# A change to a kernel

A Trainium2 kernel in raw Bass. Each change is traced through the code before it is run; then its result is given, and at the end why.

## The inputs

From the reference program:

~~~python
D_MODEL = 1024
BATCH = 1
SEQ = 512
DEPTH = 1
HEAD_DIM = 64
MOBA_HEADS = D_MODEL // (2 * HEAD_DIM)
DIFF_HEADS = D_MODEL // (4 * HEAD_DIM)
MOBA_WIDTH = MOBA_HEADS * HEAD_DIM
DIFF_QK_WIDTH = DIFF_HEADS * 2 * HEAD_DIM
DIFF_V_DIM = 2 * HEAD_DIM
DIFF_WIDTH = DIFF_HEADS * DIFF_V_DIM
MIX_WIDTH = MOBA_WIDTH + DIFF_WIDTH
IN_PROJ_WIDTH = 3 * MOBA_WIDTH + 2 * DIFF_QK_WIDTH + DIFF_WIDTH
MOBA_BLOCK = 256
MOBA_TOPK = 3
MOBA_QCHUNK = 32
DENSE_QBLOCK = 128
FFN_HIDDEN = ((8 * D_MODEL + 3 * 256 - 1) // (3 * 256)) * 256
ROPE_THETA = 10000.0
RMS_EPS = 1e-6
kernel_name = "hymba_moba_diffattn_swiglu"
_drawn_inputs = setup_inputs
def setup_inputs(seed: int = 0) -> dict:
    key = jax.random.key(seed)
    ks = jax.random.split(key, 17)
    f32 = jnp.float32
    def nrm(k, shape, scale):
        return jax.random.normal(k, shape, f32) * scale
    def gain(k, shape):
        return 1.0 + 0.02 * jax.random.normal(k, shape, f32)
    L = DEPTH
    return {
        "x": jax.random.normal(ks[0], (BATCH, SEQ, D_MODEL), f32),
        "attn_norm": gain(ks[1], (L, D_MODEL)),
        "w_in": nrm(ks[2], (L, D_MODEL, IN_PROJ_WIDTH), D_MODEL ** -0.5),
        "moba_q_norm": gain(ks[3], (L, HEAD_DIM)),
        "moba_k_norm": gain(ks[4], (L, HEAD_DIM)),
        "diff_q_norm": gain(ks[5], (L, HEAD_DIM)),
        "diff_k_norm": gain(ks[6], (L, HEAD_DIM)),
        "lambda_q1": nrm(ks[7], (L, HEAD_DIM), 0.1),
        "lambda_k1": nrm(ks[8], (L, HEAD_DIM), 0.1),
        "lambda_q2": nrm(ks[9], (L, HEAD_DIM), 0.1),
        "lambda_k2": nrm(ks[10], (L, HEAD_DIM), 0.1),
        "diff_subln": gain(ks[11], (L, DIFF_V_DIM)),
        "w_out": nrm(ks[12], (L, MIX_WIDTH, D_MODEL), MIX_WIDTH ** -0.5),
        "ffn_norm": gain(ks[13], (L, D_MODEL)),
        "w_gate": nrm(ks[14], (L, D_MODEL, FFN_HIDDEN), D_MODEL ** -0.5),
        "w_up": nrm(ks[15], (L, D_MODEL, FFN_HIDDEN), D_MODEL ** -0.5),
        "w_down": nrm(ks[16], (L, FFN_HIDDEN, D_MODEL), FFN_HIDDEN ** -0.5),
    }
def setup_inputs(seed=0):
    import zlib
    import numpy as np
    out = dict(_drawn_inputs(seed))
    spreads = {}
    factors = {'attn_norm': 2.757,
     'moba_q_norm': 8.0,
     'moba_k_norm': 8.0,
     'diff_q_norm': 4.857,
     'diff_k_norm': 4.754,
     'lambda_k1': 2.926,
     'lambda_q2': 7.528,
     'lambda_k2': 8.0,
     'diff_subln': 4.741,
     'ffn_norm': 4.152}
    for name, (base, spread) in spreads.items():
        noise = np.random.default_rng([zlib.crc32(name.encode()), seed]).standard_normal(out[name].shape)
        drawn = base * np.exp(spread * noise) if base else spread * noise
        out[name] = __import__('jax').numpy.asarray(drawn.astype(out[name].dtype))
    for name, factor in factors.items():
        out[name] = (out[name] * factor).astype(out[name].dtype)
    return out
~~~

## The kernel

This version passes the check below. Parts that the changes do not touch are left out, as marked.

~~~python
from contextlib import ExitStack
import concourse.bass as bass
from concourse import mybir
ALU = mybir.AluOpType
ACT = mybir.ActivationFunctionType
AX = mybir.AxisListType
F32 = mybir.dt.float32
F32R = mybir.dt.float32r
U32 = mybir.dt.uint32
P = 128
SEQ = 512
D = 1024
# ... lines 13 to 16 left out
TT = SEQ // P
KT = D // P
PAIRS = 8
MOBA_PAIRS = 4
FT = FFN // P
LAMBDA_INIT = 0.8 - 0.6 * 1.0
Q_GAIN, K_GAIN = KT, KT + PAIRS
RSQRT_OPS = 9
# ... lines 25 to 33 stand in the diff
G_OUT = 3 * PAIRS
G_FFN = G_OUT + KT
G_DOWN = G_FFN + 2 * FT
TILES = G_DOWN + FT
UNITS = FT // 2
HALF = SEQ // 2
KTH = KT // 2
SLOTS = 4
# ... lines 42 to 54 left out
PLACE = {q: n for n, q in enumerate(ORDER)}
PRODUCTS = len(ORDER)
AGAIN = SLOTS
FIRST = ((4, 0, 0), (4, 1, 1), (5, 0, 2), (5, 1, 3), (2, 0, 0), (2, 1, 1), (3, 0, 2), (3, 1, 3))
SUM_ORDER = [(u, n) for u in range(1, UNITS) for n in (1, 2, 3, 4)]
SUM_AT = {s: n + 1 for n, s in enumerate(SUM_ORDER)}
# ... lines 61 to 65 left out
HOMES = {("B11", c): c for c in range(CHUNKS)} | {("B21", c): 6 + c for c in range(CHUNKS)} | {
    ("B22", c): (12, 13, 6, 7, 8, 9)[c] for c in range(CHUNKS)}
SUM_HALF = UNITS // 2 + 1
def step_at(q, c):
    return DOWN.index(q) * CHUNKS + c
def chunk_pairs(c):
# ... lines 72 to 78 stand in the diff
            n = 4
            for s in shape[1:]:
                n *= s
            if at is None:
                at = cursor[0]
                cursor[0] += n
            return nc.alloc_sbuf_tensor_at(name, shape, dt, offset=at), at
        def sem(name):
            return ctx.enter_context(nc.semaphore(name))
        X, _ = place("residual", [P, TT, D], F32)
        RAW, _ = place("w_raw", [P, 4, D], F32)
        WH, at_wh = place("w_hi", [P, 4, D], F32R)
        WL, at_wl = place("w_lo", [P, 4, D], F32R)
        ident, _ = place("ident", [P, P], F32)
        mask, _ = place("mask", [P, P], F32)
        cosT, at_cos = place("cos", [P, SEQ], F32)
        sinT, _ = place("sin", [P, SEQ], F32)
        small, _ = place("small", [P, 256], F32)
        QG, at_tmp = place("q_gained", [P, SEQ], F32)
        QR, _ = place("q_rotated", [P, SEQ], F32)
        QS, _ = place("q_roped", [P, SEQ], F32)
        KG, _ = place("k_gained", [P, SEQ], F32)
# ... lines 101 to 106 stand in the diff
        G0, _ = place("gate_first", [P, SEQ], F32, at_tmp + 3 * 2048)
        T1, _ = place("w_sum_1", [P, D], F32, at_tmp + 4 * 2048)
        U1, _ = place("up_second", [P, SEQ], F32, at_tmp + 6 * 2048)
        WO, _ = place("w_out_parts", [P, 2, D], F32R, at_tmp)
        KB = 1024
        SHIFT = 320
        H1, r0 = place("h_parts", [P, KT, 2, SEQ], F32R)
        MIX, r1 = place("mixed_parts", [P, KT, 2, SEQ], F32R)
        SC, _ = place("h2_sum_parts", [P, 5, 2, KTH, HALF], F32R, r0 + SHIFT)
        LATE = [place(f"down_raw_{n}", [P, D], F32, r0 + (4 * n if n < 5 else 34) * KB)[0] for n in range(6)]
        SN, _ = place("hidden_sums", [P, UNITS, HALF], F32, r0 + 22 * KB)
        RAW1, _ = place("w_raw_odd", [P, 4, D], F32, r0 + 40 * KB + SHIFT)
        G1, _ = place("gate_second", [P, SEQ], F32, r0 + 56 * KB + SHIFT)
        U0, _ = place("up_first", [P, SEQ], F32, r0 + 58 * KB + SHIFT)
        V2B, _ = place("q16_kept_1", [P, SEQ], F32, r0 + 60 * KB + SHIFT)
        HID, _ = place("hidden", [P, FT, SEQ], F32, r0 + 62 * KB + SHIFT)
        A1, _ = place("h2_first_parts", [P, 2, KT, HALF], F32R, r0 + 106 * KB + SHIFT)
        AR, _ = place("hidden_parts", [P, SLOTS, 2, SEQ], F32R, r0 + 106 * KB + 512)
        T2, _ = place("w_sum_2", [P, D], F32, at_cos)
        V2 = (V2A, V2B)
        r2 = r1 + 32 * KB
        VF, _ = place("v_turned", [P, TT, P], F32, r2)
        QF, _ = place("q_ready", [P, SEQ], F32, r2 + 8 * KB)
        KF, _ = place("k_ready", [P, SEQ], F32, r2 + 10 * KB)
        SQQ, _ = place("q_squared", [P, SEQ], F32, r2 + 16 * KB)
        SQK, _ = place("k_squared", [P, SEQ], F32, r2 + 18 * KB)
        MSR, _ = place("mean_square_rows", [P, SEQ], F32, r2 + 2 * KB)
        KBC, _ = place("k_rstd_spread", [P, TT, 2, HEAD], F32, r2 + 20 * KB)
        ON, _ = place("o_normed", [P, TT, P], F32, r2 + 22 * KB)
        LAM0, _ = place("lambda_in", [P, 4 * HEAD], F32, r2 + 22 * KB)
        HN2, _ = place("h2_normed", [P, TT, D], F32, r2)
        JUNK2, _ = place("squares2", [P, D], F32, r2 + 16 * KB)
        G2, _ = place("ffn_gain", [P, D], F32, r2 + 20 * KB)
        r3 = r2 + 24 * KB
        H2R, _ = place("h2_by_dim", [P, KT, SEQ], F32, r3)
# ... lines 142 to 152 stand in the diff
        RQ = small[:, 96:104]
        SUM = small[:, 104:112]
        RS = small[:, 112:120]
        MX = small[:, 120:128]
        NB = small[:, 128:136]
        SS = small[:, 136:140]
        SO = small[:, 140:144]
        LP = small[:, 144:148]
        MLAM = small[:, 148:149]
        SUBG = small[:, 149:150]
        NL = small[:, 152:156]
        S2 = small[:, 156:160]
        EX = small[:, 160:176]
        EO = small[:, 176:180]
        XR = small[:, 180:184]
# ... lines 168 to 174 stand in the diff
        raw_in = [sem(f"raw_in{s}") for s in range(4)]
        raw1_in = [sem(f"raw_odd_in{s}") for s in range(4)]
        sums_w = sem("w_sums_ready")
        c_hi = sem("product_hi_ready")
        c_lo = sem("product_lo_ready")
# ... lines 180 to 190 left out
        w_hi = sem("w_hi_ready")
        w_lo = sem("w_lo_ready")
# ... lines 193 to 195 left out
        x_newton = sem("x_newton_step")
        qk_newton = sem("qk_newton_step")
        o_newton = sem("o_newton_step")
        h2_newton = sem("h2_newton_step")
        ex_ready = sem("eps_scaled")
# ... lines 201 to 207 stand in the diff
        lam_exp = sem("lambda_exps")
        lam_step = sem("lambda_step")
        lam_s = sem("lambda_ready")
        q_ev = sem("q_evacuated")
        k_ev = sem("k_evacuated")
# ... lines 213 to 247 left out
        tb_added = [sem(f"down_sum_added{c}") for c in range(CHUNKS)]
        t3_added = [sem(f"down_raw_added{c}") for c in range(CHUNKS)]
        s1_s, s2_s_, s3_s, s4_s = (sem(f"hidden_sum_{n}") for n in (1, 2, 3, 4))
        x11a_s, x12a_s, x22a_s = sem("p1_added"), sem("p16_taken"), sem("p5_added")
        x21a_s = sem("p167_added")
# ... lines 253 to 258 stand in the diff
            if moba:
                return t * 8 + (2 * qt + a + 1)
            return t * 4 + (4 * MOBA_PAIRS + qt + 1)
        def turned_at(qt, moba):
            return 3 * P if moba and qt == 0 else 0
        def maps(moba):
            return range(2) if moba else range(1)
        def unit_raw(u, role):
            return (RAW, RAW1)[u % 2][:, ROLES.index(role)]
        def unit_raw_wait(engine, u, role):
# ... lines 269 to 271 left out
            else:
                engine.wait_ge(raw_in[n], 16 * (LOADS_BEFORE[n] + u // 2 + 1))
# ... lines 274 to 320 left out
        def _(sp):
            def load(g, slot, back):
                if back:
                    sp.wait_ge(w_lo, g - (back - 1))
                sp.dma_start(RAW[:, slot], wt[g]).then_inc(raw_in[slot], 16)
            def rotate(dst, src, evac, pool, done, p):
                sp.wait_ge(evac, p * 2 + 2)
                if from_(p, 1):
# ... lines 329 to 340 stand in the diff
            sp.dma_start(LAM0[:], lams).then_inc(misc_in, 16)
            def pair_loads(p):
                load(p * 3 + 3, 0, 3)
                rotate(QR, QG, q_ev, q_step, q_rot, p)
                load(p * 3 + 4, 1, 3)
                rotate(KR, KG, k_ev, k_step, k_rot, p)
                load(p * 3 + 5, 2, 3)
            pair_loads(0)
            with sp.Fori(1, PAIRS) as p:
                pair_loads(p)
            load(RING3, 3, 0)
            for g in range(RING3 + 1, G_FFN):
                load(g, g % 4, 4)
            def unit_load(u, role):
                n = ROLES.index(role)
                if u == 0:
                    sp.wait_ge(w_lo, G_FFN - 3 + n)
                elif u == 1:
                    sp.wait_ge(wo_s, 2 * TT)
                else:
                    last = {"B11": "Q1", "B21": "Q4", "B12": "Q7", "B22": "Q3"}[role] if u > 2 else role
                    sp.wait_ge(c_lo, PLACE[last, u - 2] + 1)
                    if role == "B11" and u > 2:
                        sp.wait_ge(sums_w, SUM_AT[u - 2, 1])
                g = G_FFN + 4 * u + (role in ("B12", "B22"))
                k = (role in ("B21", "B22")) * KTH * P
                sp.dma_start(unit_raw(u, role).rearrange("p (f n) -> p f n", f=2),
                             wt[g:g + 3:2, :, k:k + KTH * P].rearrange("f p n -> p f n")).then_inc(
                                 (raw_in, raw1_in)[u % 2][n], 16)
            def down_load(role, c):
                home = HOMES[role, c]
                if tenant(home, role) == 2:
                    sp.wait_ge(c_lo, PRODUCTS + step_at("P2", home - 6) + 1)
                elif home < 8:
                    u = UNITS - 2 + home // 4
                    last = ("Q1", "Q4", "Q7", "Q3")[home % 4]
                    sp.wait_ge(c_lo, PLACE[last, u] + 1)
                    if home % 4 == 0:
                        sp.wait_ge(sums_w, SUM_AT[u, 1])
                else:
                    sp.wait_ge(c_used, done(PRODUCTS - 1))
                sp.dma_start(down_raw(role, c).rearrange("p (f n) -> p f n", n=SEQ),
                             down_rows(role, c)).then_inc(down_raw_sem(role, c), 16)
            for u in range(UNITS):
                for role in ROLES:
                    unit_load(u, role)
                if u == 0:
                    sp.wait_ge(o_turn, PAIRS - MOBA_PAIRS)
                    sp.dma_start(G2[:], gain2).then_inc(gain2_in, 16)
# ... lines 390 to 392 left out
            for n, (tt, half, added) in enumerate(((0, 0, 1), (1, 0, 1), (0, 1, 2), (1, 1, 2), (2, 1, 3), (3, 1, 3),
                                                   (2, 0, 4), (3, 0, 5))):
                sp.wait_ge(y_add, added)
                sp.dma_start(out[tt, :, half * SEQ:(half + 1) * SEQ],
                             X[:, tt, half * SEQ:(half + 1) * SEQ]).then_inc(stored, 16)
            sp.wait_ge(stored, 16 * 2 * TT)
# ... lines 399 to 415 left out
        def _(act):
            def split_hi(slot, loads):
                act.wait_ge(raw_in[slot], loads * 16)
                nc.scalar.activation(WH[:, slot], RAW[:, slot], ACT.Copy).then_inc(w_hi, 1)
            def project_hi(p, j):
                if from_(p, 1) or j >= 3:
                    act.wait_ge(w_used, p * 3 + (j - 2))
                split_hi(j % 3, p + (j // 3 + 1))
            def out_hi(g):
                if g == RING3:
                    act.wait_ge(raw_in[3], 16)
                    act.wait_ge(q_step, 3 * PAIRS)
                    act.wait_ge(k_step, 3 * PAIRS)
                    nc.scalar.activation(WO[:, 0], RAW[:, 3], ACT.Copy).then_inc(w_hi, 1)
                else:
                    k = 2 * (g - RING3 - 1)
                    act.wait_ge(raw_in[g % 4], 16 * LOADS_BEFORE[g % 4])
                    act.wait_ge(w_used, G_OUT)
                    nc.scalar.activation(H1[:, k:k + 2, 0], RAW[:, g % 4].rearrange("p (k n) -> p k n", k=2),
                                         ACT.Copy).then_inc(w_hi, 1)
            def product_hi(n):
# ... lines 437 to 447 left out
                nc.scalar.activation(WH[:, n % SLOTS], product_source(n), ACT.Copy).then_inc(c_hi, 1)
            def evacuate(p, j, bank, SQ, G, ev, col, evs, o_used):
# ... lines 450 to 457 left out
                nc.scalar.activation(G[:], ps[:, bank], ACT.Copy, scale=VEC[:, bass.ds(p + col, 1)]).then_inc(ev, 1)
            def q_evac(p, o_used):
                evacuate(p, 0, 0, SQQ, QG, q_ev, Q_GAIN, q_step, o_used)
            def k_evac(p, o_used):
                evacuate(p, 1, 1, SQK, KG, k_ev, K_GAIN, k_step, o_used)
            def v_evac(p):
# ... lines 464 to 466 left out
                nc.scalar.activation(VT[:], ps[:, 0], ACT.Copy).then_inc(v_ev, 1)
            def mean_square_copy(p):
                act.wait_ge(msr_s, p + 1)
                if from_(p, 1):
                    act.wait_ge(ms_s, p)
                rows = HEAD + 2
                nc.scalar.activation(MSR[0:rows], ps[0:rows, 7], ACT.Copy).then_inc(msr_ev, 1)
            def exps(t, v, moba):
                act.wait_ge(nb_s, t * NV + (v + 1))
                for qt in VISITS[v]:
                    W = (qt + 1) * P
# ... lines 478 to 488 left out
            def pt_copy(t, qt, moba):
                for a in maps(moba):
# ... lines 491 to 494 left out
                    nc.scalar.activation(PT[:, a, 0:qt + 1, qt * P:(qt + 1) * P],
                                         ps[:, bank, at:at + (qt + 1) * P].rearrange("p (k q) -> p k q", q=P),
                                         ACT.Copy).then_inc(pt_ev, 1)
            def o_squares(t):
                act.wait_ge(pv_s, t + 1)
                act.wait_ge(ms_s, min(t + 2, PAIRS) if isinstance(t, int) else t + 2)
                for qt in range(TT):
                    qs = slice(qt * P, (qt + 1) * P)
                    ins = nc.scalar.activation(SQQ[:, qs], ps[:, 6, qs], ACT.Square, accum_out=SO[:, qt:qt + 1])
                ins.then_inc(o_sq, 1)
            def mix_hi(t, moba):
                if moba:
                    act.wait_ge(pv_s, t + 1)
                    nc.scalar.activation(MIX[:, t, 0], ps[:, 6], ACT.Copy).then_inc(mh_s, 1)
                else:
                    act.wait_ge(o_turn, t - (MOBA_PAIRS - 1))
                    nc.scalar.activation(MIX[:, t, 0], ps[:, 6], ACT.Copy, scale=SUBG).then_inc(mh_s, 1)
            def x_squares(t, before):
                act.wait_ge(x_in[t], 16)
                if before:
# ... lines 515 to 537 stand in the diff
            exps(0, 0, True)
            exps(0, 1, True)
            pt_copy(0, 0, True)
            pt_copy(0, 1, True)
            q_evac(1, False)
            project_hi(1, 3)
            pt_copy(0, 2, True)
            exps(0, 2, True)
            k_evac(1, False)
            pt_copy(0, 3, True)
            project_hi(1, 4)
            mean_square_copy(1)
            v_evac(1)
            mix_hi(0, True)
            with act.Fori(1, MOBA_PAIRS) as t:
                project_hi(t + 1, 2)
# ... lines 554 to 616 left out
            def h2_raw(tt):
                act.wait_ge(h2_turned, tt + 1)
                nc.scalar.activation(H2R[:, :, tt * P:(tt + 1) * P],
                                     ps[:, 0:2].rearrange("p b (k q) -> p (b k) q", q=P),
                                     ACT.Copy).then_inc(h2r_s, 1)
            def first_hi(tt):
                act.wait_ge(h2r_s, tt + 1)
                qs = slice(tt * P, (tt + 1) * P)
                nc.scalar.activation(A1[:, 0, :, qs], H2R[:, :, qs], ACT.Copy).then_inc(a1_hi, 1)
            def second_hi(tt):
                act.wait_ge(h2r_s, tt + 1)
                qs, qr = slice((tt - 2) * P, (tt - 1) * P), slice(tt * P, (tt + 1) * P)
                nc.scalar.activation(SC[:, 3:5, 0, :, qs], H2R[:, :, qr].rearrange("p (b k) q -> p b k q", b=2),
                                     ACT.Copy).then_inc(a2_hi, 1)
            def sum_hi(i, source, ready, n):
                act.wait_ge(ready, n)
                nc.scalar.activation(SC[:, i, 0], source, ACT.Copy).then_inc(sc_hi, 1)
            def keep_q1(u):
# ... lines 635 to 637 left out
                nc.scalar.activation(C1[:], ps[:, bank("Q1", u)], ACT.Copy).then_inc(c1_s, 1)
# ... lines 639 to 734 left out
        def _(dve):
# ... lines 736 to 768 left out
            def project_lo(p, j):
                split_lo(j % 3, p * 3 + (j + 1))
# ... lines 771 to 782 left out
            def scales(p):
                dve.wait_ge(ms_s, p + 1)
                if not from_(p, 1):
                    dve.wait_ge(ex_ready, 1)
                means = ps[:, 7].rearrange("p (s c) -> p s c", c=HEAD)[:, :, 0:2]
                y = rsqrt(means, 16, 1.0, qk_newton, p, EX)
                if from_(p, 1):
                    dve.wait_ge(kb_s, p)
                y = y.rearrange("p (t j a) -> p t j a", t=TT, j=2)
                nc.vector.tensor_copy(KBC[:], y[:, :, 1].unsqueeze(3).broadcast_to([P, TT, 2, HEAD])).then_inc(kbc_s, 1)
                if from_(p, 1):
                    dve.wait_ge(ex_s, p * 8)
                nc.vector.tensor_scalar(RQ.rearrange("p (t a) -> p t a", a=2), y[:, :, 0], HEAD ** -0.5, None,
                                        ALU.mult).then_inc(rq_s, 1)
            def rope_cos(p, G, S, ev, step):
                dve.wait_ge(ev, p * 2 + 2)
                nc.vector.tensor_tensor(S[:], G[:], cosT[:], ALU.mult).then_inc(step, 1)
            def rope_sin(p, R, S, ready, rot, step):
                dve.wait_ge(rot, p * 64 + 64)
                nc.vector.tensor_tensor(R[:], R[:], sinT[:], ALU.mult).then_inc(step, 1)
                dve.wait_ge(step, p * 3 + 2)
                nc.vector.tensor_tensor(ready[:], S[:], R[:], ALU.add).then_inc(step, 1)
            def q_rope(p):
                if from_(p, 1):
                    dve.wait_ge(sc_s, p * NV)
                rope_cos(p, QG, QS, q_ev, q_step)
                rope_sin(p, QR, QS, QF, q_rot, q_step)
            def k_rope_cos(p):
                rope_cos(p, KG, KS, k_ev, k_step)
            def k_rope_sin(p):
                rope_sin(p, KR, KS, KS, k_rot, k_step)
            def v_scale(t):
# ... lines 815 to 819 left out
                nc.vector.tensor_tensor(VF[:], ps[:, 7].rearrange("p (t d) -> p t d", t=TT),
                                        XR.unsqueeze(2).broadcast_to([P, TT, P]), ALU.mult).then_inc(vf_s, 1)
            def k_norm(p):
                dve.wait_ge(kb_s, p + 1)
                dve.wait_ge(k_step, p * 3 + 3)
                if from_(p, 1):
                    dve.wait_ge(sc_s, p * NV)
                nc.vector.tensor_tensor(KF[:], KS[:], ps[:, 7], ALU.mult).then_inc(kn_s, 1)
            def maxima(t, v):
                n = t * NV + (v + 1)
                first, blocks = VISITS[v][0], len(VISITS[v])
# ... lines 831 to 838 left out
                for qt in VISITS[v]:
                    s0 = score_at(qt)
                    ins = nc.vector.tensor_reduce(MX[:, 2 * qt:2 * qt + 2], ps[:, 2:4, s0:s0 + (qt + 1) * P], AX.X,
                                                  ALU.max)
                ins.then_inc(mx_s, 1)
                dve.wait_ge(mx_s, n)
                dve.wait_ge(rq_s, t + 1)
                nc.vector.scalar_tensor_tensor(out=NB[:, i], in0=MX[:, i], scalar=-1.0, in1=RQ[:, i], op0=ALU.mult,
                                               op1=ALU.mult).then_inc(nb_s, 1)
            def norm(t, v, moba):
                first, blocks = VISITS[v][0], len(VISITS[v])
                i, last = 2 * first, 2 * (first + blocks)
                dve.wait_ge(ex_s, t * 8 + last)
                nc.vector.reciprocal(RS[:, i:last], SUM[:, i:last]).then_inc(rs_s, 1)
                dve.wait_ge(rs_s, t * NV + (v + 1))
                if not moba:
                    nc.vector.scalar_tensor_tensor(out=NL[:, first:first + blocks], in0=SUM[:, i:last:2], scalar=MLAM,
                                                   in1=RS[:, i + 1:last:2], op0=ALU.mult,
                                                   op1=ALU.mult).then_inc(lr_s, 1)
                    dve.wait_ge(lr_s, t * NV + (v + 1 - NV * MOBA_PAIRS))
                for qt in VISITS[v]:
                    W = (qt + 1) * P
                    p0, p1 = PR[qt % 2][:, 0, 0:W], PR[qt % 2][:, 1, 0:W]
                    if moba:
                        nc.vector.tensor_scalar(p0, p0, RS[:, 2 * qt:2 * qt + 1], None, ALU.mult).then_inc(pn_s, 1)
                        nc.vector.tensor_scalar(p1, p1, RS[:, 2 * qt + 1:2 * qt + 2], None,
                                                ALU.mult).then_inc(pn_s, 1)
# ... lines 866 to 868 left out
                if not moba and v == NV - 1:
                    sums = SUM.rearrange("p (t a) -> p t a", a=2)[:, :, 0]
                    nc.vector.scalar_tensor_tensor(out=EO, in0=sums, scalar=EPS, in1=sums, op0=ALU.mult,
                                                   op1=ALU.mult).then_inc(eo_s, 1)
            def o_norm(t):
# ... lines 874 to 876 left out
                nc.vector.tensor_tensor(ON[:], ps[:, 6].rearrange("p (t d) -> p t d", t=TT), y.unsqueeze(2).broadcast_to([P, TT, P]),
                                        ALU.mult).then_inc(on_s, 1)
            def mix_lo(t, moba):
                dve.wait_ge(mh_s, t + 1)
                if moba:
                    nc.vector.tensor_tensor(MIX[:, t, 1], ps[:, 6], MIX[:, t, 0].bitcast(F32),
                                            ALU.subtract).then_inc(ml_s, 1)
                else:
# ... lines 885 to 902 stand in the diff
            nc.vector.tensor_scalar(EX.rearrange("p (t c) -> p t c", t=TT),
# ... lines 904 to 909 stand in the diff
                                             LAM0[:, 2 * j * HEAD:(2 * j + 1) * HEAD],
                                             LAM0[:, (2 * j + 1) * HEAD:(2 * j + 2) * HEAD], ALU.mult),
                     lam_step, j + 1)
                nc.vector.tensor_reduce(LP[:, j:j + 1], LAM0[:, 2 * j * HEAD:(2 * j + 1) * HEAD], AX.X,
                                        ALU.add).then_inc(lam_dot, 1)
            nc.vector.tensor_scalar(SUBG, VEC[:, 24:25], 1.0 - LAMBDA_INIT, None, ALU.mult)
# ... lines 916 to 928 stand in the diff
            project_lo(1, 2)
            v_scale(0)
            norm(0, 0, True)
            maxima(0, 1)
            norm(0, 1, True)
            maxima(0, 2)
            project_lo(1, 3)
            norm(0, 2, True)
            q_rope(1)
            k_rope_cos(1)
            project_lo(1, 4)
            scales(1)
            k_rope_sin(1)
            k_norm(1)
# ... lines 943 to 1010 left out
            def add_residual(half, tt):
                dve.wait_ge(wo_s, TT * half + tt + 1)
                at = (slice(None), tt, slice(half * SEQ, (half + 1) * SEQ))
                nc.vector.tensor_tensor(X[at], ps[:, OUT_BANKS[half][tt]], X[at], ALU.add).then_inc(res, 1)
            def first_lo(tt):
                dve.wait_ge(a1_hi, tt + 1)
                qs = slice(tt * P, (tt + 1) * P)
                nc.vector.tensor_tensor(A1[:, 1, :, qs], H2R[:, :, qs], A1[:, 0, :, qs].bitcast(F32),
                                        ALU.subtract).then_inc(a1_lo, 1)
            def second_lo(tt):
                dve.wait_ge(a2_hi, tt - 1)
                qs, qr = slice((tt - 2) * P, (tt - 1) * P), slice(tt * P, (tt + 1) * P)
                nc.vector.tensor_tensor(SC[:, 3:5, 1, :, qs], H2R[:, :, qr].rearrange("p (b k) q -> p b k q", b=2),
                                        SC[:, 3:5, 0, :, qs].bitcast(F32), ALU.subtract).then_inc(a2_lo, 1)
            def sums(tt):
                dve.wait_ge(h2r_s, tt + 1)
                first, second = slice((tt - 2) * P, (tt - 1) * P), slice(tt * P, (tt + 1) * P)
                nc.vector.tensor_tensor(SR[:, 0, :, first], H2R[:, 0:KTH, second], H2R[:, KTH:KT, second],
                                        ALU.subtract).then_inc(sa_s, 1)
# ... lines 1030 to 1093 left out
            def down_lo(s):
                n, q, c = PRODUCTS + s, DOWN[s // CHUNKS], s % CHUNKS
                cs = slice(0, chunk_pairs(c) * SEQ)
# ... lines 1097 to 1105 left out
            def hidden_sum_1(part):
                first, count = part_pairs(part)
# ... lines 1108 to 1111 left out
            def hidden_sum_3(part):
                first, count = part_pairs(part)
# ... lines 1114 to 1116 left out
            def hidden_sum_2(part):
                first, count = part_pairs(part)
# ... lines 1119 to 1121 left out
            def hidden_sum_4(part):
                first, count = part_pairs(part)
# ... lines 1124 to 1140 left out
            for tt in range(TT):
# ... lines 1142 to 1148 left out
                nc.vector.scalar_tensor_tensor(out=HN2[:, tt], in0=X[:, tt], scalar=y, in1=G2[:], op0=ALU.mult,
                                               op1=ALU.mult).then_inc(hn, 1)
# ... lines 1151 to 1193 left out
            for s in range(SLOTS, STEPS):
# ... lines 1195 to 1224 left out
                if s == step_at("P4", 3):
                    dve.wait_ge(x22a_s, 1)
                    fold("P7", 1, 1, 0, ALU.subtract, y_add)
                    fold("P7", 1, 0, 0, ALU.add, x21a_s)
            dve.wait_ge(x21a_s, 1)
            for t in range(2):
                dve.wait_ge(y_done, t + 1)
                at = (slice(None), 2 + t, slice(0, SEQ))
                nc.vector.tensor_tensor(X[at], ps[:, 6 + t], X[at], ALU.add).then_inc(y_add, 1)
        @block.tensor
        def _(pe):
            def product(dst, lh, ll, rh, rl, start, stop):
                nc.tensor.matmul(dst, lh, rh, start=start, stop=False, skip_group_check=True)
                nc.tensor.matmul(dst, lh, rl, start=False, stop=False, skip_group_check=True)
# ... lines 1239 to 1247 stand in the diff
                        pe.wait_ge(k_ev, p * 2)
                    if j == 2:
                        pe.wait_ge(q_ev, p * 2 + 2)
                if j == 0 and not from_(p, 1):
                    pe.wait_ge(hh, k + 1)
                    pe.wait_ge(hl, k + 1)
                w = slice(k * P, (k + 1) * P)
                ins = product(ps[:, j % 2], WH[:, j, w], WL[:, j, w], H1[:, k, 0], H1[:, k, 1], k == 0, k == KT - 1)
                if k == KT - 1:
                    ins.then_inc(w_used, 1)
            def mean_square_rows(p):
                pe.wait_ge(k_ev, p * 2 + 1)
                if from_(p, 1):
                    pe.wait_ge(vf_s, p)
                for at, SQ in ((slice(0, 2), SQQ), (slice(HEAD, HEAD + 2), SQK)):
                    ins = nc.tensor.matmul(ps[at, 7], IND, SQ[:], start=True, stop=True, skip_group_check=True)
                ins.then_inc(msr_s, 1)
            def mean_squares(p):
                pe.wait_ge(msr_ev, p + 1)
                rows = HEAD + 2
                for tt in range(TT):
                    ins = nc.tensor.transpose(ps[:, 7, tt * P:tt * P + rows], MSR[0:rows, tt * P:(tt + 1) * P],
                                              ident[0:rows, 0:rows])
                ins.then_inc(ms_s, 1)
            def spread_k(p):
                pe.wait_ge(kbc_s, p + 1)
                for tt in range(TT):
                    ins = nc.tensor.transpose(ps[:, 7, tt * P:(tt + 1) * P],
                                              KBC[:, tt].rearrange("p a e -> p (a e)"), ident[:])
                ins.then_inc(kb_s, 1)
            def turn_v(t):
                pe.wait_ge(v_ev, t + 1)
                pe.wait_ge(kn_s, t + 1)
                for tt in range(TT):
                    ins = nc.tensor.transpose(ps[:, 7, tt * P:(tt + 1) * P], VT[:, tt * P:(tt + 1) * P], ident[:])
                ins.then_inc(v_turn, 1)
            def scores(t, v):
                first = VISITS[v][0]
# ... lines 1286 to 1288 left out
                if from_(t, 1) or v >= 1:
                    pe.wait_ge(ex_s, t * 8 + 2 * first)
                rows = (slice(0, HEAD), slice(HEAD, P))
                for qt in VISITS[v]:
                    W = (qt + 1) * P
                    at = score_at(qt)
                    for a in range(2):
                        ins = nc.tensor.matmul(ps[:, 2 + a, at:at + W], QF[rows[a], qt * P:W], KF[rows[a], 0:W],
                                               start=True, stop=True, skip_group_check=True)
                ins.then_inc(sc_s, 1)
            def turn_p(t, qt, moba):
                for a in maps(moba):
# ... lines 1301 to 1308 left out
                    for kt in range(qt + 1):
                        ins = nc.tensor.transpose(ps[:, bank, at + kt * P:at + (kt + 1) * P],
                                                  PR[qt % 2][:, a, kt * P:(kt + 1) * P], ident[:])
                    ins.then_inc(pt_s, 1)
            def heads_out(t, part, moba):
# ... lines 1314 to 1318 left out
                if moba:
                    for kt in (2 * part, 2 * part + 1):
                        qs = slice(kt * P, SEQ)
                        for a in range(2):
                            rows = slice(a * HEAD, (a + 1) * HEAD)
                            ins = nc.tensor.matmul(ps[rows, 6, qs], VF[:, kt, rows], PT[:, a, kt, qs], start=kt == 0,
                                                   stop=kt == TT - 1, skip_group_check=True)
                else:
                    for qt in ((0, 1, 2), (3,))[part]:
                        qs = slice(qt * P, (qt + 1) * P)
                        for kt in range(qt + 1):
                            ins = nc.tensor.matmul(ps[:, 6, qs], PT[:, 0, kt, qs], VF[:, kt], start=kt == 0,
                                                   stop=kt == qt, skip_group_check=True)
                if part == 1:
                    ins.then_inc(pv_s, 1)
            def turn_o(t):
                pe.wait_ge(on_s, t - (MOBA_PAIRS - 1))
                for qt in range(TT):
                    ins = nc.tensor.transpose(ps[:, 6, qt * P:(qt + 1) * P], ON[:, qt], ident[:])
                ins.then_inc(o_turn, 1)
            def w_out(half, tt, k):
                cs = slice((k % 2) * SEQ, (k % 2 + 1) * SEQ)
                g = G_OUT + KT // 2 * half + k // 2
                if half == 1:
                    wh, wl = H1[:, k, 0], H1[:, k, 1]
                elif g < RING3:
                    wh, wl = WH[:, k // 2, cs], WL[:, k // 2, cs]
                else:
                    wh, wl = WO[:, 0, cs], WO[:, 1, cs]
                pe.wait_ge(w_lo, g + 1)
                pe.wait_ge(ml_s, k + 1)
                qs = slice(tt * P, (tt + 1) * P)
                ins = product(ps[:, OUT_BANKS[half][tt]], MIX[:, k, 0, qs], MIX[:, k, 1, qs], wh, wl, k == 0, k == KT - 1)
                if (half, tt, k) == (0, TT - 1, KT - 3):
# ... lines 1353 to 1372 stand in the diff
            mean_squares(0)
            for n in range(19, 24):
                project(0, n)
            def filler(p):
                done = [0]
                def fill(n):
                    for m in range(done[0], done[0] + n):
                        project(p, m)
# ... lines 1381 to 1502 left out
            def turn_h2(tt):
# ... lines 1504 to 1508 left out
                for k in range(KT):
                    ins = nc.tensor.transpose(ps[:, k // 4, (k % 4) * P:(k % 4 + 1) * P], HN2[:, tt, k * P:(k + 1) * P],
# ... lines 1511 to 1519 left out
            def first_product(i):
                bank, half, slot = FIRST[i]
# ... lines 1522 to 1527 left out
                for f in range(2):
# ... lines 1529 to 1532 left out
                    for k in range(KTH):
# ... lines 1534 to 1538 left out
                        ins = product(ps[:, bank, f * HALF:(f + 1) * HALF], WH[:, slot, w], WL[:, slot, w], rh, rl,
                                      half == 0 and f == 0 and k == 0, k == KTH - 1)
                ins.then_inc(c_used, 1)
            def gate_product(n):
# ... lines 1543 to 1566 left out
                for f in range(2):
                    for k in range(KTH):
# ... lines 1569 to 1575 left out
                        ins = product(ps[:, bank(q, u), f * HALF:(f + 1) * HALF], WH[:, n % SLOTS, w],
                                      WL[:, n % SLOTS, w], rh, rl,
                                      q in ("Q1", "Q2", "Q5") and f == 0 and k == 0, k == KTH - 1)
                ins.then_inc(c_used, 1)
            def down(s, pair, t):
# ... lines 1581 to 1583 left out
                qs, cs = slice(pair * HALF + t * P, pair * HALF + (t + 1) * P), slice(pair * SEQ, (pair + 1) * SEQ)
# ... lines 1585 to 1595 left out
            for s in range(STEPS - TAIL):
# ... lines 1597 to 1606 left out
                for pair in range(chunk_pairs(s % CHUNKS)):
                    for t in range(2):
                        ins = down(s, pair, t)
                ins.then_inc(c_used, 1)
            for s in range(STEPS - TAIL, STEPS):
                down_ready(s)
            for t in range(2):
                for s in range(STEPS - TAIL, STEPS):
                    for pair in range(chunk_pairs(s % CHUNKS)):
                        ins = down(s, pair, t)
                ins.then_inc(y_done, 1)
def kernel(**inputs):
# ... lines 1619 to 1622 left out
    a = {k: _np.ascontiguousarray(v) for k, v in inputs.items()}
    f32 = _np.float32
    def columns(w, c):
        return w[:, c:c + P].reshape(KT, P, P).transpose(1, 0, 2).reshape(P, D)
# ... lines 1627 to 1630 left out
        for j in range(3):
            tiles.append(columns(w_in, base + (j * MOBA_PAIRS + n) * P))
    tiles += [*a["w_out"][0].reshape(KT // 2, 2, P, 2, SEQ).transpose(3, 0, 2, 1, 4).reshape(KT, P, D)]
    for f in range(FT):
        tiles.append(columns(a["w_gate"][0], f * P))
        tiles.append(columns(a["w_up"][0], f * P))
    for f in range(FT):
        tiles.append(a["w_down"][0][f * P:(f + 1) * P])
    vec = _np.zeros((P, 28), f32)
    vec[:, 0:8] = a["attn_norm"][0].reshape(KT, P).T
    for p in range(PAIRS):
        kind = "moba" if p < MOBA_PAIRS else "diff"
        vec[:, 8 + p] = _np.tile(a[kind + "_q_norm"][0], 2)
        vec[:, 16 + p] = _np.tile(a[kind + "_k_norm"][0], 2)
    vec[:, 24] = a["diff_subln"][0]
    lams = _np.concatenate([a[n][0] for n in ("lambda_q1", "lambda_k1", "lambda_q2", "lambda_k2")])
    inv = (1.0 / (f32(10000.0) ** (_np.arange(0, HEAD, 2, dtype=f32) / f32(HEAD)))).astype(f32)
    ang = _np.arange(SEQ, dtype=f32)[None, :] * inv[:, None]
    cos = _np.tile(_np.cos(ang), (4, 1)).astype(f32)
    sin = _np.tile(_np.concatenate([-_np.sin(ang), _np.sin(ang)]), (2, 1)).astype(f32)
# ... lines 1651 to 1660 stand in the diff
        "mask": mask,
        "cos": cos,
        "sin": sin,
    }
    nc = _bacc.Bacc("TRN2", target_bir_lowering=False, num_devices=1)
    args = [nc.dram_tensor(n, v.shape, _mybir.dt.from_np(v.dtype), kind="ExternalInput").ap() for n, v in arrays.items()]
    out = nc.dram_tensor("out", (TT, P, D), _mybir.dt.float32, kind="ExternalOutput").ap()
    build(nc, *args, out)
    r = _run(nc, [arrays], core_ids=[0])
    return r.results[0]["out"].reshape(1, SEQ, D)
~~~

## The check

Each version is built for the chip and then run in the instruction-level simulator with its race detector on. The run must end, and the outputs must be finite and agree with the reference within bounds. A version can fail by a data race, a semaphore race, a deadlock, NaN or inf, wrong values, a read of memory that it has not written, or a refusal by the build. The simulator fills memory that was never written with NaN and refuses most reads of bytes that still belong to an earlier tile. The race detector takes semaphore waits and drains, with what follows from them, as order. Queue order serves between TensorE's matmuls and transposes, except in the row-tile case below; on another engine it does not order a compute instruction's write after an earlier compute instruction's read, whatever the distance. It also counts as data races, when nothing orders them, two engines on one PSUM bank and 32-partition quadrant, reads included; two matmuls from different row tiles of one tiling mode into one bank and quadrant; and two Pool instructions in which different Q7 cores both read or both write the same 16 partitions, the cores being counted from each operand's start partition. A wait on an engine's compute instruction covers its earlier compute instructions. Most reads of SBUF or PSUM bytes last written under another tensor's name are refused, padding included.

## Change 1, to the kernel above

~~~diff
--- before.py
+++ after.py
@@ -25,9 +25,12 @@
 CUBIC = 3.0 / 8.0
 RSQRT_MAGIC = 0x5F3759DF
 MASKED = -(2.0 ** 127)
-WARM = 4
+WARM = 12
 VISITS = ((0, 1), (2,), (3,))
 NV = len(VISITS)
+FIRST_HALF, SECOND_HALF = slice(0, D // 2), slice(D // 2, D)
+NVEC = 28
+X_CHUNKS = ((0,), (1,), (2, 3), (4, 5), (6, 7))
 def score_at(qt):
     return 2 * P if qt == 0 else 0
 OUT_BANKS = ((0, 1, 7, 2), (4, 5, 6, 3))
@@ -72,7 +75,7 @@
     return min(2, UNITS - 2 * c)
 def tenant(home, role):
     return 1 + (role == "B22" and home in (6, 7, 8, 9))
-def build(nc, x, wt, vec, gain2, lams, ident_in, mask_in, cos_in, sin_in, out):
+def build(nc, x, xt, wt, gain2, lams, ident_in, mask_in, cos_in, sin_in, out):
     with ExitStack() as ctx:
         cursor = [16512]
         def place(name, shape, dt, at=None):
@@ -101,6 +104,7 @@
         KR, _ = place("k_rotated", [P, SEQ], F32)
         KS, _ = place("k_roped", [P, SEQ], F32)
         VT, _ = place("v_by_dim", [P, SEQ], F32)
+        XA, _ = place("vectors_and_x_by_dim", [P, NVEC + 6 * SEQ], F32, at_tmp - 4 * NVEC)
         C1, _ = place("q1_kept", [P, SEQ], F32, at_tmp)
         V3, _ = place("q167_kept", [P, SEQ], F32, at_tmp + 2048)
         V2A, _ = place("q16_kept_0", [P, SEQ], F32, at_tmp + 2 * 2048)
@@ -142,11 +146,13 @@
         SR, _ = place("h2_sums", [P, 4, KTH, HALF], F32, r2 + 2 * KB + SHIFT)
         PT, _ = place("probsT", [P, 2, TT, SEQ], F32, r3)
         JUNK, _ = place("squares", [P, 2, D], F32, r3 + 16 * KB)
+        XB, _ = place("x_by_dim_last", [P, 2 * SEQ], F32, r3)
+        ZERO, _ = place("zeros", [P, P], F32, r2)
         PR0, _ = place("probs_0", [P, 2, SEQ], F32, at_wh + 3 * 4 * D)
         PR1, _ = place("probs_1", [P, 2, SEQ], F32, at_wl + 3 * 4 * D)
         PR = (PR0, PR1)
-        VEC = small[:, 0:28]
-        IND = small[:, 26:28]
+        VEC = small[:, 256 - NVEC:256]
+        IND = VEC[:, 26:28]
         NA = small[:, 32:48]
         NY = small[:, 64:80]
         NZ = small[:, 80:96]
@@ -168,7 +174,10 @@
         ps = ctx.enter_context(nc.psum_tensor("ps", [P, 8, SEQ], F32))
         x_in = [sem(f"x_in{t}") for t in range(TT)]
         ident_in_s = sem("ident_in")
-        small_in = sem("small_in")
+        xt_in = [sem(f"x_by_dim_in{c}") for c in range(len(X_CHUNKS))]
+        half_in = [sem(f"w_half_in{j}") for j in range(2)]
+        half_hi, half_lo = sem("w_half_hi_ready"), sem("w_half_lo_ready")
+        zero_s = sem("zeros_ready")
         rope_in = sem("rope_in")
         misc_in = sem("misc_in")
         gain2_in = sem("gain2_in")
@@ -201,7 +210,6 @@
         xr_s = sem("x_rstd_kept")
         s2_s = sem("residual_squared")
         hn = sem("h2_normed")
-        x_turned = sem("x_turned")
         hh = sem("h_hi_ready")
         hl = sem("h_lo_ready")
         lam_dot = sem("lambda_dots")
@@ -253,6 +261,10 @@
         y_done = sem("down_rows")
         y_add = sem("output_added")
         stored = sem("stored")
+        def x_by_dim(k):
+            return XA[:, NVEC + k * SEQ:NVEC + (k + 1) * SEQ] if k < 6 else XB[:, (k - 6) * SEQ:(k - 5) * SEQ]
+        def chunk_of(k):
+            return next(c for c, ks in enumerate(X_CHUNKS) if k in ks)
         def from_(t, n):
             return not isinstance(t, int) or t >= n
         def turned(t, qt, a, moba):
@@ -329,12 +341,31 @@
                     sp.wait_ge(pool, p * 3)
                 for b in range(4):
                     sp.dma_start(dst[32 * b:32 * b + 32], src[32 * (b ^ 1):32 * (b ^ 1) + 32]).then_inc(done, 16)
+            def load_x(c):
+                first, last = X_CHUNKS[c][0], X_CHUNKS[c][-1]
+                if c == 0:
+                    sp.dma_start(XA[:, 0:NVEC + SEQ], xt[:, 0:NVEC + SEQ]).then_inc(xt_in[c], 16)
+                elif last < 6:
+                    cs = slice(NVEC + first * SEQ, NVEC + (last + 1) * SEQ)
+                    sp.dma_start(XA[:, cs], xt[:, cs]).then_inc(xt_in[c], 16)
+                else:
+                    sp.dma_start(XB[:], xt[:, NVEC + 6 * SEQ:NVEC + 8 * SEQ]).then_inc(xt_in[c], 16)
+            def load_half(j):
+                sp.dma_start(RAW[:, j, FIRST_HALF], wt[j, :, FIRST_HALF]).then_inc(half_in[j], 16)
+            def load_rest(j):
+                sp.dma_start(RAW[:, j, SECOND_HALF], wt[j, :, SECOND_HALF]).then_inc(raw_in[j], 16)
+            load_x(0)
+            load_half(0)
+            load_x(1)
+            load_x(2)
+            load_half(1)
+            load_rest(0)
+            load_x(3)
+            load_x(4)
+            load_rest(1)
+            load(2, 2, 0)
             for t in range(TT):
                 sp.dma_start(X[:, t], x[t]).then_inc(x_in[t], 16)
-                if t == 1:
-                    load(0, 0, 0)
-            load(1, 1, 0)
-            load(2, 2, 0)
             sp.dma_start(cosT[:], cos_in).then_inc(rope_in, 16)
             sp.dma_start(sinT[:], sin_in).then_inc(rope_in, 16)
             sp.dma_start(mask[:], mask_in).then_inc(misc_in, 16)
@@ -515,23 +546,31 @@
                     act.wait_ge(x_sq, before)
                 nc.scalar.activation(JUNK[:, 0], X[:, t], ACT.Square, accum_out=SS[:, t:t + 1]).then_inc(x_sq, 1)
             act.dma_start(ident[:], ident_in).then_inc(ident_in_s, 16)
-            act.dma_start(small[:, 0:28], vec).then_inc(small_in, 16)
+            def h_hi(k):
+                act.wait_ge(xt_in[chunk_of(k)], 16)
+                nc.scalar.activation(H1[:, k, 0], x_by_dim(k), ACT.Copy, scale=VEC[:, k:k + 1]).then_inc(hh, 1)
+            def early_hi(j, half):
+                act.wait_ge(half_in[j] if half == FIRST_HALF else raw_in[j], 16)
+                ins = nc.scalar.activation(WH[:, j, half], RAW[:, j, half], ACT.Copy)
+                ins.then_inc(half_hi if half == FIRST_HALF else w_hi, 1)
+            for k in range(KT):
+                h_hi(k)
+                if k == 0:
+                    early_hi(0, FIRST_HALF)
+                if k == 3:
+                    early_hi(1, FIRST_HALF)
+                    early_hi(0, SECOND_HALF)
+            early_hi(1, SECOND_HALF)
+            project_hi(0, 2)
             x_squares(0, 0)
-            project_hi(0, 0)
+            q_evac(0, False)
             x_squares(2, 1)
-            act.wait_ge(small_in, 16)
-            for k in range(KT):
-                act.wait_ge(x_turned, k + 1)
-                nc.scalar.activation(H1[:, k, 0], ps[:, k], ACT.Copy, scale=VEC[:, k:k + 1]).then_inc(hh, 1)
-            project_hi(0, 1)
-            project_hi(0, 2)
+            k_evac(0, False)
             x_squares(3, 2)
-            q_evac(0, False)
+            mean_square_copy(0)
             project_hi(0, 3)
             act.wait_ge(lam_dot, 2)
             nc.scalar.activation(LP[:, 2:4], LP[:, 0:2], ACT.Exp).then_inc(lam_exp, 1)
-            k_evac(0, False)
-            mean_square_copy(0)
             v_evac(0)
             project_hi(0, 4)
             project_hi(1, 2)
@@ -885,18 +924,34 @@
                     nc.vector.scalar_tensor_tensor(out=MIX[:, t, 1], in0=ps[:, 6], scalar=SUBG,
                                                    in1=MIX[:, t, 0].bitcast(F32), op0=ALU.mult,
                                                    op1=ALU.subtract).then_inc(ml_s, 1)
+            nc.vector.memset(ZERO[:], 0.0).then_inc(zero_s, 1)
+            def h_lo(k):
+                dve.wait_ge(hh, k + 1)
+                nc.vector.scalar_tensor_tensor(out=H1[:, k, 1], in0=x_by_dim(k), scalar=VEC[:, k:k + 1],
+                                               in1=H1[:, k, 0].bitcast(F32), op0=ALU.mult,
+                                               op1=ALU.subtract).then_inc(hl, 1)
+            def early_lo(j, half):
+                if half == FIRST_HALF:
+                    dve.wait_ge(half_hi, j + 1)
+                else:
+                    dve.wait_ge(w_hi, j + 1)
+                ins = nc.vector.tensor_tensor(WL[:, j, half], RAW[:, j, half], WH[:, j, half].bitcast(F32),
+                                              ALU.subtract)
+                ins.then_inc(half_lo if half == FIRST_HALF else w_lo, 1)
+            for k in range(KT):
+                h_lo(k)
+                if k == 0:
+                    early_lo(0, FIRST_HALF)
+                if k == 3:
+                    early_lo(1, FIRST_HALF)
+                    early_lo(0, SECOND_HALF)
+            early_lo(1, SECOND_HALF)
+            project_lo(0, 2)
             dve.wait_ge(x_in[1], 16)
             nc.vector.scalar_tensor_tensor(out=JUNK[:, 1], in0=X[:, 1], scalar=1.0, in1=X[:, 1], op0=ALU.mult,
                                            op1=ALU.mult, accum_out=SS[:, 1:2]).then_inc(x_sq_dve, 1)
-            project_lo(0, 0)
-            dve.wait_ge(small_in, 16)
-            for k in range(KT):
-                dve.wait_ge(hh, k + 1)
-                nc.vector.scalar_tensor_tensor(out=H1[:, k, 1], in0=ps[:, k], scalar=VEC[:, k:k + 1],
-                                               in1=H1[:, k, 0].bitcast(F32), op0=ALU.mult,
-                                               op1=ALU.subtract).then_inc(hl, 1)
-            project_lo(0, 1)
-            project_lo(0, 2)
+            dve.wait_ge(rope_in, 32)
+            q_rope(0)
             dve.wait_ge(x_sq, 3)
             dve.wait_ge(x_sq_dve, 1)
             y = rsqrt(SS, TT, 1.0 / D, x_newton, 0)
@@ -904,6 +959,11 @@
                                     NA[:, 0:TT].unsqueeze(2).broadcast_to([P, TT, 4]), EPS, None,
                                     ALU.mult).then_inc(ex_ready, 1)
             nc.vector.tensor_copy(XR, y).then_inc(xr_s, 1)
+            scales(0)
+            k_rope_cos(0)
+            k_rope_sin(0)
+            k_norm(0)
+            project_lo(0, 3)
             dve.wait_ge(misc_in, 32)
             for j in range(2):
                 step(nc.vector.tensor_tensor(LAM0[:, 2 * j * HEAD:(2 * j + 1) * HEAD],
@@ -916,13 +976,6 @@
             dve.wait_ge(lam_exp, 1)
             step(nc.vector.tensor_tensor(MLAM, LP[:, 3:4], LP[:, 2:3], ALU.subtract), lam_step, 3)
             nc.vector.tensor_scalar(MLAM, MLAM, -LAMBDA_INIT, None, ALU.add).then_inc(lam_s, 1)
-            project_lo(0, 3)
-            dve.wait_ge(rope_in, 32)
-            q_rope(0)
-            scales(0)
-            k_rope_cos(0)
-            k_rope_sin(0)
-            k_norm(0)
             project_lo(0, 4)
             dve.wait_ge(lam_s, 1)
             maxima(0, 0)
@@ -1239,9 +1292,14 @@
                 return nc.tensor.matmul(dst, ll, rh, start=False, stop=stop, skip_group_check=True)
             def project(p, n):
                 j, k = divmod(n, KT)
-                if k == 0:
+                early = not from_(p, 1) and j < 2
+                if early and k == 0:
+                    pe.wait_ge(half_hi, j + 1)
+                    pe.wait_ge(half_lo, j + 1)
+                if k == (KTH if early else 0):
                     pe.wait_ge(w_hi, p * 3 + (j + 1))
                     pe.wait_ge(w_lo, p * 3 + (j + 1))
+                if k == 0:
                     if j == 0 and from_(p, 1):
                         pe.wait_ge(v_ev, p)
                     if j == 1 and from_(p, 1):
@@ -1353,20 +1411,14 @@
                     ins.then_inc(ring_used, 1)
                 if k == KT - 1:
                     ins.then_inc(wo_s, 1)
-            pe.wait_ge(ident_in_s, 16)
+            pe.wait_ge(zero_s, 1)
             for n in range(WARM):
-                nc.tensor.matmul(ps[:, 0, 0:P], ident[:], ident[:], start=True, stop=True)
-            for tt in range(TT):
-                pe.wait_ge(x_in[tt], 16)
-                for k in range(KT):
-                    ins = nc.tensor.transpose(ps[:, k, tt * P:(tt + 1) * P], X[:, tt, k * P:(k + 1) * P], ident[:])
-                    if tt == TT - 1:
-                        ins.then_inc(x_turned, 1)
-            for n in range(12):
+                nc.tensor.matmul(ps[:, 0, 0:P], ZERO[:], ZERO[:], start=True, stop=True)
+            for n in (*range(0, 4), *range(8, 12), *range(4, 8), *range(12, 16)):
                 project(0, n)
             pe.wait_ge(hl, KT)
-            for n in range(12, 17):
-                project(0, n)
+            project(0, 16)
+            pe.wait_ge(ident_in_s, 16)
             mean_square_rows(0)
             for n in range(17, 19):
                 project(0, n)
@@ -1651,10 +1703,11 @@
     vec[0:HEAD, 26] = 1.0 / HEAD
     vec[HEAD:P, 27] = 1.0 / HEAD
     mask = _np.triu(_np.full((P, P), MASKED, f32), 1)
+    by_dim = a["x"].reshape(SEQ, KT, P).transpose(2, 1, 0).reshape(P, KT * SEQ)
     arrays = {
         "x": a["x"].reshape(TT, P, D),
+        "xt": _np.ascontiguousarray(_np.concatenate([vec, by_dim], axis=1)),
         "wt": _np.stack(tiles),
-        "vec": vec,
         "gain2": _np.ascontiguousarray(_np.broadcast_to(a["ffn_norm"][0], (P, D))),
         "lams": _np.ascontiguousarray(_np.broadcast_to(lams, (P, 4 * HEAD))),
         "ident": _np.eye(P, dtype=f32),
~~~

### Trace

1. The diff, hunk by hunk.
- Constants: `WARM` 4 to 12; `FIRST_HALF`, `SECOND_HALF`, `NVEC = 28` and `X_CHUNKS` are new.
- `build`: `vec` leaves the arguments and `xt` enters.
- `XA` is placed at `at_tmp - 4 * NVEC`, `XB` at r3, `ZERO` at r2. `VEC` moves to `small[:, 228:256]`, and `IND` with it.
- Semaphores: `small_in` and `x_turned` go; `xt_in`, `half_in`, `half_hi`, `half_lo` and `zero_s` come.
- SP: loads of x by dim and split weight halves, then X.
- ScalarE and VectorE: the split of h reads `x_by_dim(k)` in SBUF instead of PSUM banks 0 to 7; `early_hi` and `early_lo` are new; the prologue is reordered.
- PE: `project` has an early case; X transposes go; warm-up uses `ZERO`; projection order changes.
- Host: `xt` is `vec` joined to `by_dim`.

2. Addresses. The cursor starts at 16512. X takes 16384 bytes to 32896, RAW to 49280, WH to 65664, WL to 82048. ident ends at 82560, mask at 83072, cos at 85120, sin at 87168. `small` holds 256 floats, 87168 to 88192. So `at_tmp` = 88192. QG, QR, QS, KG, KR and KS take 2048 bytes each, to 100480, and VT follows. `XA` starts at 88192 - 112 = 88080 and holds 28 + 3072 floats, 12400 bytes, ending at 100480. It covers the last 112 bytes of `small` and exactly QG to KS. VT is untouched.

3. Who writes the bytes of `VEC`? `VEC = small[:, 256 - NVEC:256]` starts at 87168 + 912 = 88080, the same address as `XA[:, 0:28]`. The only printed write is `sp.dma_start(XA[:, 0:NVEC + SEQ], xt[:, 0:NVEC + SEQ])`, under the name `vectors_and_x_by_dim`. The old `act.dma_start(small[:, 0:28], vec)` is deleted. The other slices of `small` that are printed (NA at 32, up to XR at 180:184) stay below column 228.

4. Who reads them? `h_hi(0)` waits `xt_in[0] >= 16` and runs `activation(H1[:, 0, 0], x_by_dim(0), ACT.Copy, scale=VEC[:, 0:1])`. The input is `XA[:, 28:540]`, which agrees with its writer's name. The scale is an operand of tensor `small`. Its bytes are in place in value, and the wait orders them, but they were last written under `XA`. The check refuses most reads of bytes last written under another tensor's name. Nothing rewrites them through `small`. The numbers would be correct on physical memory; the ownership rule is what is broken. The read is unconditional and is the first compute access of ScalarE in this path. `h_lo`, the gains in `evacuate`, `SUBG` and the `IND` matmuls repeat the same kind of read.

5. Are the other aliases of this kind? `ZERO` is written by `memset(ZERO[:], 0.0)` and read after `pe.wait_ge(zero_s, 1)`, under its own name. `XB` is loaded as `XB` and read as `XB`. XA's x columns are read only as XA. QG is later written by `evacuate` as QG before its readers. Only VEC crosses names.

6. Can QG be overwritten while XA is being read? `q_evac(0)` evacuates product j = 0; the lines of its wait are left out. PE issues n = 7 only after `hh` and `hl` reach 8, so every h_hi and h_lo is complete when that product ends. If the omitted wait is on `w_used`, as the bank needs, that covers it. The SP rotate waits on `q_ev` first. No conflict shows in the printed lines.

7. Weight halves. `load_half(0)` raises half_in[0] to 16 and `load_rest(0)` raises raw_in[0] to 16; the same for slot 1. Each semaphore has one DMA in flight, so no partial increments mix. half_hi counts 1, 2. w_hi counts 1 (slot 0), 2 (slot 1), 3 from `project_hi(0, 2)`. `early_lo(0, SECOND_HALF)` waits w_hi 1 and `early_lo(1, SECOND_HALF)` waits 2: matched. The second RAW load of slot 0 waits `w_lo >= 1`; that increment comes on VectorE after its first-half instruction, and a wait covers the earlier ones.

8. PE order. n runs 0-3, 8-11, 4-7, 12-15. For j = 0 at k = 0 it waits half_hi 1 and half_lo 1; n = 8 waits 2; n = 4 waits w_hi and w_lo 1; n = 12 waits 2. Producers emit first half 1 after k = 3 and then second half 0, with h 4 onward later: no cycle. Banks 0 and 1 keep separate accumulation groups, each started at k = 0. By the Trainium skill's PSUM page, first_mm clears only its own bank, so interleaving is sound.

9. Could the reordered prologue hang? For n = 16 PE waits q_ev 2, given by `q_evac(0)`. `mean_square_copy(0)` precedes ScalarE's wait on lam_dot. VectorE reaches lam_dot after `k_norm(0)`, which needs spread_k, behind PE's n = 23, and the SP rotation of k, which needs early w_lo counts, q_ev and k_ev. ScalarE has passed k_evac by then. `project_hi(0, 3)` needs w_used 1. The chain ends.

10. Operand legality. The h_lo instruction has SBUF inputs all starting at partition 0, so the quadrants agree. The fp32 zero matmul output is 128 columns in bank 0. DMA rows are contiguous and start on 4-byte boundaries.

11. Weighing. Counts, waits and values close on the printed lines. The remaining fault is step 4: `VEC` belongs to `small`, but its bytes come from a DMA under `XA`. It is met on every schedule at the first `h_hi`, before any output exists. The forecast is a refused read of another tensor's bytes.

Verdict before the run: it reads memory that it has not written, or goes out of bounds (chance of passing: 7 in 100).

### Result

The version was refused by the build.

~~~text
AssertionError: SBUF tensor vectors_and_x_by_dim_65 offset=88080 not aligned to 32
  line 1721, in kernel: build(nc, *args, out)
  line 107, in build: XA, _ = place("vectors_and_x_by_dim", [P, NVEC + 6 * SEQ], F32, at_tmp - 4 * NVEC)
  line 88, in place: return nc.alloc_sbuf_tensor_at(name, shape, dt, offset=at), at
~~~

## Trying a fix

The message says that `vectors_and_x_by_dim` is placed at 88080, which is not a multiple of 32. The change places `XA` at `at_tmp - 4 * NVEC`; with `at_tmp` = 88192 and `NVEC` = 28, that is 88192 - 112 = 88080, or 2752.5 times 32. The prefix has to be a multiple of eight floats. With 32 it starts at 88064, and the x columns still start at `at_tmp`. The host's `vec` must grow with it, because the DMAs index `xt` by `NVEC`. Step 4 names another fault behind this one: `VEC` reads, through `small`, bytes loaded under `XA`. Taking `VEC` from `XA` gives those reads their writer's name, `IND` included, and needs no copy or extra wait.

~~~diff
--- before.py
+++ after.py
@@ -30,5 +30,5 @@
 NV = len(VISITS)
 FIRST_HALF, SECOND_HALF = slice(0, D // 2), slice(D // 2, D)
-NVEC = 28
+NVEC = 32
 X_CHUNKS = ((0,), (1,), (2, 3), (4, 5), (6, 7))
 def score_at(qt):
@@ -152,5 +152,5 @@
         PR1, _ = place("probs_1", [P, 2, SEQ], F32, at_wl + 3 * 4 * D)
         PR = (PR0, PR1)
-        VEC = small[:, 256 - NVEC:256]
+        VEC = XA[:, 0:NVEC]
         IND = VEC[:, 26:28]
         NA = small[:, 32:48]
@@ -1689,5 +1689,5 @@
     for f in range(FT):
         tiles.append(a["w_down"][0][f * P:(f + 1) * P])
-    vec = _np.zeros((P, 28), f32)
+    vec = _np.zeros((P, NVEC), f32)
     vec[:, 0:8] = a["attn_norm"][0].reshape(KT, P).T
     for p in range(PAIRS):
~~~

88064 is 2752 times 32, and `XA` still ends at 100480, before `VT`. Its start lies above the last printed `small` slice, which ends at 87904. Host columns and DMA offsets share `NVEC`. Later writes to `QG` through `KS` do not touch the vector prefix, so it stays owned by `XA`. The remaining risk is a left-out wait before those tensors overwrite x, or a left-out use of the last columns of `small`. Both look unlikely, so a pass is expected. Chance of passing: 83 in 100.

The patched version read memory that it had not written, or went out of bounds.

~~~text
RuntimeError: Attempt to read data for psum tensor ps (id: 1) accessed memory that's partially uninitialized
~~~

### A second try, on top of the first

The run shows the first fault gone: the build placed `XA`, and another fault that the refusal hid now shows. The message names PSUM tensor `ps`, but no bank. In the printed lines, `mean_square_rows(0)` writes only rows 0 to 1 and 64 to 65 of bank 7, whereas `mean_square_copy(0)` reads rows 0 to 65. Rows 2 to 63 once held the transposes of X, which filled all of banks 0 to 7; the change deleted them. Later pairs find bank 7 filled by `spread_k` and `turn_v`. The repair can give these rows finite data before the copy, which reads them. The zero warm-up can do so: its 12 products, moved to bank 7 over its four 128-column parts, cover all 512 columns. Bank 0 needs none, because its first projection writes it whole.

~~~diff
--- before.py
+++ after.py
@@ -1414,5 +1414,6 @@
             pe.wait_ge(zero_s, 1)
             for n in range(WARM):
-                nc.tensor.matmul(ps[:, 0, 0:P], ZERO[:], ZERO[:], start=True, stop=True)
+                qs = slice((n % TT) * P, (n % TT + 1) * P)
+                nc.tensor.matmul(ps[:, 7, qs], ZERO[:], ZERO[:], start=True, stop=True)
             for n in (*range(0, 4), *range(8, 12), *range(4, 8), *range(12, 16)):
                 project(0, n)
~~~

The twelve products write every column of bank 7 on all 128 partitions. A later `start=True` clears written-bits but keeps data, as it did over the old transposes. `msr_s` follows them on TensorE, so the copy on ScalarE is ordered, and no engine reads bank 7 earlier in the printed lines. The count of products is unchanged. What remains is a left-out read that also relied on the deleted transposes, or a later race; the printed full-bank reads have full writers. Chance of passing: 85 in 100.

The patched version passed the check.

The run confirms the placement and the bank 7 fill together, in the simulator and not on a chip. The patch cures both faults and keeps all of the change; it costs four padding floats per partition in `XA`. That `VEC` had to leave `small` is not proven, since no run tested that hunk alone. A VectorE memset of bank 7, ordered before `mean_square_rows(0)`, would be another place to supply the data.

## Why change 1 failed

The build asserts that a tensor placed by `nc.alloc_sbuf_tensor_at` starts on its alignment; the rule comes from the first message. The printed explicit offsets of the passing kernel kept it, being sums of aligned sizes on aligned bases.

The second rule is the check's: most reads, that of `mean_square_copy(0)` among them, may not include memory that was never written, even where the later values are not used. Until the change, the turning of X gave `mean_square_copy(0)` its unused rows.

On a chip. The build refuses this version, so no program exists and nothing reaches a chip.

The trace in hindsight. Step 2 computed the start of `XA` and used it only for overlaps. It never divided it by 32. Step 10 tested alignment only for DMA rows, "start on 4-byte boundaries", which is element alignment and not the allocator's rule for a tensor's start. The address sums of step 2 recount correctly.

Steps 3 and 4 found a real mismatch: the vectors are written under `XA` and read under `small`. Under the stated check that read would be refused, but it is not run, because the build ends first. The patched version does not have it. Step 11 therefore ranked first a fault that needs a built program.

Its claim that step 4 was the remaining fault is also false beyond the alignment. Step 1 noted that the X transposes go, but no step asked which later reads had relied on the data they left. Step 9 followed `mean_square_copy(0)` for its order alone. Comparing its rows with those that `mean_square_rows(0)` writes would have shown the gap in bank 7 that the second run met.

To carry over. When a change places an SBUF tensor at a computed explicit offset, reduce that offset modulo 32 before tracing its contents. Placed just below an aligned base, a header of 28 fp32 values (112 bytes) breaks alignment where 32 values (128 bytes) keep it. When a change deletes writes to PSUM, look for later reads wider than the writes that remain.
